# A change to a kernel

A Trainium2 kernel in Tile. Each change is traced through the code before it is run; then its result is given, and at the end why.

## The inputs

From the reference program:

~~~python
D_MODEL = 1024
BATCH = 1
SEQ = 1024
DEPTH = 1
DEC_BATCH = 8
DEC_SEQ = 16
PAST_LEN = 1024
CHUNK = 64
HEAD_DIM = 64
N_HEADS = D_MODEL // HEAD_DIM
N_HEADS_SB = N_HEADS // 2
N_HEADS_CB = N_HEADS - N_HEADS_SB
W_SB = N_HEADS_SB * HEAD_DIM
W_CB = N_HEADS_CB * HEAD_DIM
MIX_WIDTH = W_SB + W_CB
BAND_CHUNKS = 8
BAND = BAND_CHUNKS * CHUNK
REL_MAX = 128
D_FF = -(-8 * D_MODEL // (3 * 256)) * 256
PLE_DIM = 256
QBLOCK = 128
EPS = 1e-6
kernel_name = "hymba_stickbreak_chunkband_stream_step"
_drawn_inputs = setup_inputs
def setup_inputs(seed: int = 0) -> dict:
    key = jax.random.key(seed)
    ks = jax.random.split(key, 24)
    n = jax.random.normal
    f = jnp.float32
    lb = min(BAND, PAST_LEN)
    return {
        "x_prompt": n(ks[0], (BATCH, SEQ, D_MODEL), f),
        "x_sample": n(ks[1], (DEC_BATCH, DEC_SEQ, D_MODEL), f),
        "p_prompt": n(ks[2], (DEPTH, BATCH, SEQ, PLE_DIM), f),
        "p_sample": n(ks[3], (DEPTH, DEC_BATCH, DEC_SEQ, PLE_DIM), f),
        "cache_sb_k": n(ks[4], (DEPTH, DEC_BATCH, PAST_LEN, N_HEADS_SB, HEAD_DIM), f),
        "cache_sb_v": n(ks[5], (DEPTH, DEC_BATCH, PAST_LEN, N_HEADS_SB, HEAD_DIM), f),
        "cache_cb_k": n(ks[6], (DEPTH, DEC_BATCH, lb, N_HEADS_CB, HEAD_DIM), f),
        "cache_cb_v": n(ks[7], (DEPTH, DEC_BATCH, lb, N_HEADS_CB, HEAD_DIM), f),
        "g_mix": 1.0 + 0.05 * n(ks[8], (DEPTH, D_MODEL), f),
        "w_in": n(ks[9], (DEPTH, D_MODEL, 3 * MIX_WIDTH), f) * D_MODEL ** -0.5,
        "rel_table": 0.5 * n(ks[10], (DEPTH, 2 * REL_MAX + 1, N_HEADS_CB), f),
        "g_out_sb": 1.0 + 0.05 * n(ks[11], (DEPTH, W_SB), f),
        "g_out_cb": 1.0 + 0.05 * n(ks[12], (DEPTH, W_CB), f),
        "w_out": n(ks[13], (DEPTH, MIX_WIDTH, D_MODEL), f) * MIX_WIDTH ** -0.5,
        "g_ffn": 1.0 + 0.05 * n(ks[14], (DEPTH, D_MODEL), f),
        "w_gate": n(ks[15], (DEPTH, D_MODEL, D_FF), f) * D_MODEL ** -0.5,
        "w_up": n(ks[16], (DEPTH, D_MODEL, D_FF), f) * D_MODEL ** -0.5,
        "w_down": n(ks[17], (DEPTH, D_FF, D_MODEL), f) * D_FF ** -0.5,
        "g_ple": 1.0 + 0.05 * n(ks[18], (DEPTH, D_MODEL), f),
        "w_ple_gate": n(ks[19], (DEPTH, D_MODEL, D_MODEL), f) * D_MODEL ** -0.5,
        "w_ple_proj": n(ks[20], (DEPTH, PLE_DIM, D_MODEL), f) * PLE_DIM ** -0.5,
        "g_final": 1.0 + 0.05 * n(ks[21], (D_MODEL,), f),
    }
def setup_inputs(seed=0):
    import zlib
    import numpy as np
    out = dict(_drawn_inputs(seed))
    spreads = {}
    factors = {'g_ple': 21.545}
    for name, (base, spread) in spreads.items():
        noise = np.random.default_rng([zlib.crc32(name.encode()), seed]).standard_normal(out[name].shape)
        drawn = base * np.exp(spread * noise) if base else spread * noise
        out[name] = __import__('jax').numpy.asarray(drawn.astype(out[name].dtype))
    for name, factor in factors.items():
        out[name] = (out[name] * factor).astype(out[name].dtype)
    return out
~~~

## The kernel

This version passes the check below.

~~~python
from contextlib import ExitStack
from itertools import zip_longest
import numpy as np
import concourse.bacc as _bacc
import concourse.bass as bass
import concourse.tile as tile
from concourse import mybir
from concourse._compat import with_exitstack
from concourse.bass_utils import run_bass_kernel_spmd as _run
from concourse.masks import make_identity
F32 = mybir.dt.float32
F32R = mybir.dt.float32r
BF16 = mybir.dt.bfloat16
AF = mybir.ActivationFunctionType
ALU = mybir.AluOpType
AX = mybir.AxisListType
PSUM = bass.MemoryType.PSUM
DRAM = bass.MemoryType.DRAM
P = 128
D = 1024
KT = 8
NP = 8
NT = 9
HD = 64
DFF = 2816
EPS = 1e-6
NEG = -1e30
def interleave(main, side, ratio):
    due = 0.0
    for _ in main:
        due += ratio
        while due >= 1.0:
            due -= 1.0
            if next(side, "end") == "end":
                due = float("-inf")
    for _ in side:
        pass
@with_exitstack
def tile_hymba_step(
    ctx: ExitStack,
    tc: tile.TileContext,
    x_prompt: bass.AP,
    x_sample: bass.AP,
    p_prompt: bass.AP,
    p_sample: bass.AP,
    cache_sb_k: bass.AP,
    cache_sb_v: bass.AP,
    cache_cb_k: bass.AP,
    cache_cb_v: bass.AP,
    g_mix: bass.AP,
    w_in: bass.AP,
    rel: bass.AP,
    rel_new: bass.AP,
    g_out_sb: bass.AP,
    g_out_cb: bass.AP,
    w_out: bass.AP,
    g_ffn: bass.AP,
    w_gate: bass.AP,
    w_up: bass.AP,
    w_down: bass.AP,
    g_ple: bass.AP,
    w_ple_gate: bass.AP,
    w_ple_proj: bass.AP,
    g_final: bass.AP,
    consts: bass.AP,
    y_prompt: bass.AP,
    y_sample: bass.AP,
    sb_k_p: bass.AP,
    sb_v_p: bass.AP,
    cb_k_p: bass.AP,
    cb_v_p: bass.AP,
    sb_k_s: bass.AP,
    sb_v_s: bass.AP,
    cb_k_s: bass.AP,
    cb_v_s: bass.AP,
):
    nc = tc.nc
    V, A, G, T = nc.vector, nc.scalar, nc.gpsimd, nc.tensor
    cst = ctx.enter_context(tc.tile_pool(name="cst", bufs=1))
    dram = ctx.enter_context(tc.tile_pool(name="dram", bufs=1, space=DRAM))
    ident = cst.tile([P, P], F32, name="ident")
    make_identity(nc, ident)
    identb = cst.tile([P, P], BF16, name="identb")
    V.tensor_copy(identb, ident)
    maskb = cst.tile([P, P], BF16, name="maskb")
    G.memset(maskb, 0.0)
    G.affine_select(out=maskb, in_=maskb, pattern=[[-1, P]], compare_op=ALU.is_ge, fill=NEG, base=-1,
                    channel_multiplier=1)
    nhalf = cst.tile([P, 16], F32, name="nhalf")
    V.memset(nhalf, -0.5)
    twice = cst.tile([P, HD], F32, name="twice")
    V.tensor_copy(twice[0:HD], ident[0:HD, 0:HD])
    V.tensor_copy(twice[HD:P], ident[HD:P, HD:P])
    g_out = cst.tile([P, KT], F32, name="g_out")
    zero = cst.tile([P, P], F32, name="zero")
    V.memset(zero, 0.0)
    x_tok = [x_prompt[0, t * P : (t + 1) * P, :] for t in range(NP)] + [x_sample.rearrange("b i d -> (b i) d")]
    p_tok = [p_prompt[0, 0, t * P : (t + 1) * P, :] for t in range(NP)] + [
        p_sample[0].rearrange("b i d -> (b i) d")
    ]
    y_tok = [y_prompt[0, t * P : (t + 1) * P, :] for t in range(NP)] + [y_sample.rearrange("b i d -> (b i) d")]
    def mm3(out, ah, al, bh, bl, start, stop):
        T.matmul(out, lhsT=ah, rhs=bh, start=start, stop=False)
        T.matmul(out, lhsT=ah, rhs=bl, start=False, stop=False)
        T.matmul(out, lhsT=al, rhs=bh, start=False, stop=stop)
    def sub(eng, out, a, hi):
        eng.tensor_tensor(out, a, hi.bitcast(F32), op=ALU.subtract)
    def rstd_of(pool, ss, n, scale, tag):
        r = pool.tile([P, n], F32, name="r_" + tag, tag="r_" + tag)
        V.tensor_scalar(r[:, :n], ss, scale, EPS, op0=ALU.mult, op1=ALU.add)
        G.tensor_tensor(r[:, :n], r[:, :n], nhalf[:, :n], op=ALU.pow)
        return r
    def load_row(pool, src, tag):
        t_ = pool.tile([P, D], F32, name="row_" + tag, tag=tag)
        nc.sync.dma_start(t_, src.broadcast_to([P, D]))
        return t_
    class Chunks:
        def __init__(self, pool, pre, width, raws, pairs):
            self.pool, self.pre, self.width, self.raws, self.pairs = pool, pre, width, raws, pairs
        def raw(self, src, k, n):
            r = self.pool.tile([P, self.width], F32, name=self.pre + "raw", tag=self.pre + "raw", bufs=self.raws)
            v = r[:, : k * n].rearrange("p (k n) -> p k n", k=k)
            nc.sync.dma_start(v, src)
            return v
        def pair(self, k, n):
            out = []
            for part in ("hi", "lo"):
                t_ = self.pool.tile([P, self.width], F32R, name=self.pre + part, tag=self.pre + part, bufs=self.pairs)
                out.append(t_[:, : k * n].rearrange("p (k n) -> p k n", k=k))
            return out
        def parts(self, v, k, n, cuts, eng=None):
            h, l = self.pair(k, n)
            s = k // cuts
            for i in range(cuts):
                o = slice(i * s, (i + 1) * s)
                A.copy(h[:, o], v[:, o])
                sub(eng or G, l[:, o], v[:, o], h[:, o])
            return h, l
        def load(self, src, k, n, cuts=2):
            return self.parts(self.raw(src, k, n), k, n, cuts)
    def cols(w, c, n=256):
        return w[:, c * n : (c + 1) * n].rearrange("(k p) c -> p k c", p=P)
    class Transposed:
        def __init__(self):
            self.t = [[[None, None] for g in range(3)] for n in "hl"]
        def add(self, pool, half, name):
            for n in range(2):
                for g in range(3):
                    self.t[n][g][half] = pool.tile([P, KT // 2, 384], F32R, name=f"{name}{'hl'[n]}{g}{half}")
        def rows(self, g, k):
            return [self.t[n][g][k // 4][:, k % 4] for n in range(2)]
        def tok(self, t, k):
            g, o = divmod(t, 3)
            return [v[:, o * P : (o + 1) * P] for v in self.rows(g, k)]
        def dst(self, t, half):
            g, o = divmod(t, 3)
            return [self.t[n][g][half][:, :, o * P : (o + 1) * P] for n in range(2)]
    def transposed(pst, h, hT, t):
        for half in range(2):
            dh, dl = hT.dst(t, half)
            pt = pst.tile([P, 512], F32, name="pt", tag="T")
            for j in range(4):
                c = (half * 4 + j) * P
                T.transpose(pt[:, j * P : (j + 1) * P], h[:, c : c + P], ident)
            pv = pt.rearrange("p (k n) -> p k n", k=4)
            A.copy(dh, pv)
            sub(V, dl, pv, dh)
    def normed(pool, x, g_row, t, bufs=2):
        h = pool.tile([P, D], F32, name="hrow", tag="hrow", bufs=bufs)
        ss = pool.tile([P, 1], F32, name="ss", tag="ss")
        A.activation(h, x, AF.Square, accum_out=ss)
        r = rstd_of(pool, ss, 1, 1.0 / D, "n")
        V.scalar_tensor_tensor(h, x, r[:, 0:1], g_row, op0=ALU.mult, op1=ALU.mult)
        return h
    qkT = [[[dram.tile([4, P, NT * P], F32, name=f"{nm}T{g}{n}") for n in "hl"] for nm in "qk"] for g in range(2)]
    vhl = [dram.tile([2, NT * P, 512], F32, name=f"v{g}") for g in range(2)]
    mixp = [dram.tile([NP * P, P], F32, name=f"mixp{i}") for i in range(8)]
    proj = dram.tile([NT * P, D], F32, name="proj")
    mixs = [dram.tile([8 * P, HD], F32, name=f"mixs{i}") for i in range(2)]
    kv_prompt = {(0, 1): sb_k_p, (0, 2): sb_v_p, (1, 1): cb_k_p, (1, 2): cb_v_p}
    kv_sample = {(0, 1): sb_k_s, (0, 2): sb_v_s, (1, 1): cb_k_s, (1, 2): cb_v_s}
    def qkv_group(grp, ch, hT, stg, pso, pst):
        def parts(n, src, scale=1.0):
            hl = [stg.tile([P, 384], F32R, name=f"st{x}", tag=f"st{x}")[:, :n] for x in "hl"]
            if scale == 1.0:
                A.copy(hl[0], src)
                sub(V, hl[1], src, hl[0])
            else:
                A.activation(hl[0], src, AF.Copy, scale=scale)
                V.scalar_tensor_tensor(hl[1], src, scale, hl[0].bitcast(F32), op0=ALU.mult, op1=ALU.subtract)
            return [x.bitcast(F32) for x in hl]
        def transposed_out(w, c, g, hl):
            for x in range(2):
                nc.sync.dma_start(qkT[grp][w][x][c, :, g * 384 : (g + 1) * 384], hl[x])
        order = [(w, c) for w in (0, 1, 2) for c in range(2)]
        for i, (w, c) in enumerate(order):
                if i == 0:
                    nxt = ch.load(cols(w_in[0], (grp * 3 + w) * 2 + c), KT, 256, 4)
                wh, wl = nxt
                if i + 1 < len(order):
                    w2, c2 = order[i + 1]
                    nxt = ch.load(cols(w_in[0], (grp * 3 + w2) * 2 + c2), KT, 256, 2)
                if w == 0:
                    for pr in range(2):
                        m = slice(pr * P, (pr + 1) * P)
                        for g in range(3):
                            ps = pso.tile([P, 384], F32, name="ps", tag="O")
                            for k in range(KT):
                                mm3(ps, wh[:, k, m], wl[:, k, m], *hT.rows(g, k), k == 0, k == KT - 1)
                            transposed_out(0, c * 2 + pr, g, parts(384, ps, HD**-0.5))
                            yield
                    continue
                for g in range(3):
                    st = stg.tile([P, 3, 256], F32, name="st", tag="st", bufs=2)
                    for o in range(3):
                        ps = pso.tile([P, 256], F32, name="ps", tag="O")
                        for k in range(KT):
                            mm3(ps, *hT.tok(g * 3 + o, k), wh[:, k], wl[:, k], k == 0, k == KT - 1)
                        (V.tensor_copy if o % 2 else A.copy)(st[:, o], ps)
                        if o < 2:
                            yield
                    if w == 1:
                        for pr in range(2):
                            pt = pst.tile([P, 384], F32, name="pt", tag="T")
                            for o in range(3):
                                T.transpose(pt[:, o * P : (o + 1) * P], st[:, o, pr * P : (pr + 1) * P], ident)
                            transposed_out(1, c * 2 + pr, g, parts(384, pt))
                    else:
                        sv = stg.tile([P, 12, 2, HD], F32R, name="sv", tag="sv", bufs=1)
                        flat = st.rearrange("p t (h d) -> p (t h) d", d=HD)
                        A.copy(sv[:, :, 0, :], flat)
                        sub(G, sv[:, :, 1, :], flat, sv[:, :, 0, :])
                        nc.sync.dma_start(
                            vhl[grp][c, g * 384 : (g + 1) * 384, :].rearrange("(t p) n -> p t n", p=P),
                            sv.bitcast(F32).rearrange("p (t h) x d -> p t (h x d)", t=3),
                        )
                    first = 4 if grp else 0
                    ts_ = [t for t in range(g * 3, g * 3 + 3) if first <= t < NP]
                    if ts_:
                        lo, hi = ts_[0], ts_[-1] + 1
                        nc.sync.dma_start(
                            kv_prompt[grp, w][0, 0, (lo - first) * P : (hi - first) * P, c * 4 : c * 4 + 4, :]
                            .rearrange("(t p) h d -> p t (h d)", p=P),
                            st[:, lo - g * 3 : hi - g * 3],
                        )
                    if g == 2:
                        nc.sync.dma_start(
                            kv_sample[grp, w][0, :, :, c * 4 : c * 4 + 4, :].rearrange("b i h d -> (b i) (h d)"),
                            st[:, 2],
                        )
                    yield
    def decode(ch, dk):
        sel = dk.tile([P, 2, P], F32, name="sel")
        nc.sync.dma_start(sel, consts[:, 0:256].rearrange("p (a b) -> p a b", a=2))
        causal = dk.tile([P, 16], F32, name="causal")
        nc.sync.dma_start(causal, consts[:, 256:272])
        bias = dk.tile([P, 528], F32, name="bias")
        nc.sync.dma_start(bias, rel_new)
        new = {}
        def sample(grp, what):
            if what == "v":
                t_ = dk.tile([P, 2, 4, 2, HD], F32R, name="sv")
                nc.sync.dma_start(t_.bitcast(F32).rearrange("p c h x d -> p c (h x d)"),
                                  vhl[grp][:, NP * P :, :].rearrange("c p n -> p c n"))
                new[grp, what] = [t_[:, :, :, x, :] for x in range(2)]
                return
            for x in range(2):
                t_ = dk.tile([P, 4, P], F32R, name=f"s{what}{x}", tag=f"s{what}{x}")
                nc.sync.dma_start(t_.bitcast(F32), qkT[grp]["qk".index(what)][x][:, :, NP * P :].rearrange("c p n -> p c n"))
                new.setdefault((grp, what), []).append(t_)
        for what in "qk":
            sample(0, what)
        qbd = []
        for i in range(2):
            pair = [dk.tile([P, 4, P], F32R, name=f"qbd{i}{j}") for j in range(2)]
            for t_ in pair:
                G.tensor_copy(t_, zero.unsqueeze(1).broadcast_to([P, 4, P]))
            qbd.append(pair)
        yield
        nkc = [4, 2]
        batch = [{"grp": grp, "b": b} for grp in range(2) for b in range(8)]
        seq = []
        for n in range(17):
            ks = [("k", n, c) for c in range(nkc[batch[n]["grp"]])] if n < 16 else []
            vs = [("v", n - 1, c) for c in range(nkc[batch[n - 1]["grp"]])] if n else []
            for pieces in zip_longest(ks, vs):
                seq += [x for x in pieces if x]
        raws, split = {}, {}
        def fetch(i):
            kind, n, c = seq[i]
            grp, b = batch[n]["grp"], batch[n]["b"]
            src = ((cache_sb_k, cache_cb_k) if kind == "k" else (cache_sb_v, cache_cb_v))[grp]
            src = src[0, b, c * 256 : (c + 1) * 256]
            raws[i] = ch.raw(src.rearrange("(n p) h d -> p n (h d)", p=P), 2, 512)
        def prepare(i):
            kind, n, c = seq[i]
            st, raw = batch[n], raws.pop(i)
            grp, b = st["grp"], st["b"]
            last = c == nkc[grp] - 1
            if kind == "v":
                h, l = ch.parts(raw, 2, 512, 1)
                own = [st["wn"]] if last else []
                split[i] = h, l, flip([st["w"][:, n * P : (n + 1) * P] for n in (2 * c, 2 * c + 1)] + own)
                return
            if c == 0:
                qT = new[grp, "q"]
                q = st["q"] = qbd[n % 2]
                for part in range(2):
                    for half in range(2):
                        s = slice(half * 64, half * 64 + 64)
                        flat = q[part].rearrange("p a b -> p (a b)")[s]
                        dst = bass.AP(
                            tensor=flat.tensor,
                            offset=flat[:, half * 16 : half * 16 + 1].offset,
                            ap=[flat.ap[0], [160, 4], [1, 16]],
                        )
                        G.tensor_copy(dst, qT[part][s, :, b * 16 : b * 16 + 16].bitcast(F32))
                st["w"] = dk.tile([P, nkc[grp] * 256 + 16], F32, name="wdec", tag="w", bufs=2)
                st["mx"] = None
            nk = 272 if last else 256
            kh, kl = ch.pair(4, nk)
            for m in range(2):
                pt = ps["d"].tile([P, 512], F32, name="pt", tag="T")
                for pr in range(4):
                    T.transpose(pt[:, pr * P : (pr + 1) * P], raw[:, m, pr * P : (pr + 1) * P], ident)
                pv = pt.rearrange("p (k n) -> p k n", k=4)
                A.copy(kh[:, :, m * P : (m + 1) * P], pv)
                sub(V, kl[:, :, m * P : (m + 1) * P], pv, kh[:, :, m * P : (m + 1) * P])
            if last:
                kT = new[grp, "k"]
                G.tensor_copy(kh[:, :, 256:272], kT[0][:, :, b * 16 : b * 16 + 16].bitcast(F32))
                G.tensor_copy(kl[:, :, 256:272], kT[1][:, :, b * 16 : b * 16 + 16].bitcast(F32))
                if n == 7:
                    sample(1, "q")
                    sample(1, "k")
            split[i] = kh, kl, None
        def flip(srcs):
            pt = ps["d"].tile([P, 512], F32, name="pt", tag="T")
            for i, src in enumerate(srcs):
                T.transpose(pt[:, i * P : (i + 1) * P], src, ident)
            wt = dk.tile([P, 3, 2, P], F32R, name="wt", tag="wt", bufs=2)[:, : len(srcs)]
            wv = wt.rearrange("p n q (h x i) -> p (n q h) x i", h=4, x=2)
            pv = pt[:, : len(srcs) * P].rearrange("p (m i) -> p m i", i=16)
            A.copy(wv[:, :, 0, :], pv)
            sub(V, wv[:, :, 1, :], pv, wv[:, :, 0, :])
            return wt
        def scores(st, c, kh, kl):
            grp = st["grp"]
            nk = 272 if c == nkc[grp] - 1 else 256
            q, w = st["q"], st["w"][:, c * 256 : c * 256 + nk]
            sc = ps["s"].tile([P, 512], F32, name="sdec", tag="S")[:, :nk]
            for pr in range(4):
                mm3(sc, q[0][:, pr], q[1][:, pr], kh[:, pr], kl[:, pr], pr == 0, pr == 3)
            if grp == 0:
                A.activation(w, sc, AF.Sigmoid)
            else:
                mx = dk.tile([P, 1], F32, name="mx", tag="mx", bufs=4)
                V.tensor_tensor_reduce(w, sc, bias[:, c * 256 : c * 256 + nk], 1.0,
                                       -3e38 if st["mx"] is None else st["mx"], ALU.add, ALU.max, accum_out=mx)
                st["mx"] = mx
        def weights(st):
            n_old = nkc[st["grp"]] * 256
            n_all = n_old + 16
            if st["grp"] == 0:
                w = st["w"]
                G.tensor_tensor(w[:, n_old:], w[:, n_old:], causal, op=ALU.mult)
                keep = dk.tile([P, n_all], F32, name="keep", tag="keep", bufs=1)
                G.tensor_scalar(keep, w, -1.0, 1.0, op0=ALU.mult, op1=ALU.add)
                rev = keep[:, ::-1]
                V.tensor_tensor_scan(rev, rev, zero[:, 0:1].to_broadcast([P, n_all]), 1.0, op0=ALU.mult, op1=ALU.add)
                V.tensor_tensor(w[:, : n_all - 1], w[:, : n_all - 1], keep[:, 1:], op=ALU.mult)
                st["rs"] = None
            else:
                w, mx = st["w"], st["mx"]
                sm = dk.tile([P, 1], F32, name="sm", tag="sm", bufs=2)
                rs = dk.tile([P, 1], F32, name="rs", tag="rs", bufs=2)
                V.tensor_scalar(mx, mx, -1.0, None, op0=ALU.mult)
                A.activation(w, w, AF.Exp, bias=mx, accum_out=sm)
                V.reciprocal(rs, sm)
                st["rs"] = rs
            wn = dk.tile([P, P], F32, name="wn", tag="wn", bufs=2)
            G.tensor_copy(wn, zero[:, :P])
            b = st["b"]
            G.tensor_copy(wn[:, b * 16 : b * 16 + 16], st["w"][:, n_old:])
            st["wn"] = wn
        def outputs(st, c, vh, vl, wt):
            if c == 0:
                st["acc"] = ps["a"].tile([P, 2, 256], F32, name="acc", tag="A")
            acc, last = st["acc"], nkc[st["grp"]] - 1
            def add(wt_, vh_, vl_, first, last):
                for q in range(2):
                    s = wt_[:, q]
                    T.matmul(acc[:, q], lhsT=s, rhs=vh_[:, q], start=(first and q == 0), stop=False)
                    T.matmul(acc[:, q], lhsT=s, rhs=vl_[:, q], start=False, stop=(last and q == 1))
            for n in range(2):
                add(wt[:, n], *[v[:, n].rearrange("p (q c) -> p q c", q=2) for v in (vh, vl)], c == 0 and n == 0, False)
            if c == last:
                if st["b"] == 0:
                    sample(st["grp"], "v")
                add(wt[:, 2], *new[st["grp"], "v"], False, True)
        def finish(st):
            b, acc = st["b"], st["acc"]
            own = dk.tile([P, 2, 64], F32, name="own", tag="own", bufs=2)
            av = acc.rearrange("p q (h d) -> p q h d", h=4)
            for h in range(4):
                s = slice(h * 32, h * 32 + 32)
                (V.tensor_copy if h % 2 else A.copy)(own[s], av[s, :, h, :])
            po = ps["d"].tile([P, 64], F32, name="po", tag="T")
            for q in range(2):
                T.matmul(po, lhsT=sel[:, q], rhs=own[:, q], start=(q == 0), stop=(q == 1))
            ss = dk.tile([P, 1], F32, name="ssd", tag="ssd", bufs=2)
            on = dk.tile([P, 64], F32, name="on", tag="on", bufs=2)
            ow = dk.tile([P, 64], F32, name="ow", tag="ow", bufs=2)
            if st["rs"] is not None:
                V.tensor_scalar(on, po, st["rs"], None, op0=ALU.mult)
            else:
                V.tensor_copy(on, po)
            A.activation(ow, on, AF.Square, accum_out=ss)
            r = rstd_of(dk, ss, 1, 1.0 / HD, "d")
            V.tensor_scalar(ow, on, r[:, 0:1], None, op0=ALU.mult)
            nc.sync.dma_start(mixs[st["grp"]][b * P : (b + 1) * P, :], ow)
        fetch(0)
        fetch(1)
        prepare(0)
        for i, (kind, n, c) in enumerate(seq):
            if i + 2 < len(seq):
                fetch(i + 2)
            late = i + 1 < len(seq) and seq[i + 1][2] == 0 and kind == "k"
            if i + 1 < len(seq) and not late:
                prepare(i + 1)
            h, l, wt = split.pop(i)
            if kind == "k":
                scores(batch[n], c, h, l)
                if c == nkc[batch[n]["grp"]] - 1:
                    weights(batch[n])
            else:
                outputs(batch[n], c, h, l, wt)
                if c == nkc[batch[n]["grp"]] - 1:
                    finish(batch[n])
            if late:
                prepare(i + 1)
            yield
    def attention(ap_, ps, lag):
        def prepare(p8):
            grp, pr = divmod(p8, 4)
            st = {"pr": pr, "grp": grp}
            if grp:
                st["rs"] = ap_.tile([P, NP, 2], F32, name="rsum", tag="rsum", bufs=2)
            return st
        def head(st, hh):
            grp, pr = st["grp"], st["pr"]
            hs = slice(hh * 64, hh * 64 + 64)
            (qh, ql), (kh, kl) = [[qkT[grp][w][x][pr] for x in range(2)] for w in range(2)]
            hd = {}
            for nm, parts in (("qq", (ql, qh) if hh else (qh, ql)), ("kkh", (kh, kh))):
                t_ = ap_.tile([P, D], F32R, name=nm, tag=nm, bufs=2)
                for i in range(2):
                    nc.sync.dma_start(t_[i * 64 : i * 64 + 64].bitcast(F32), parts[i][hs, :D])
                hd[nm] = t_
            if hh == 0:
                st["kl"] = ap_.tile([P, D], F32R, name="kl", tag="kl", bufs=2)
                nc.sync.dma_start(st["kl"].bitcast(F32), kl[:, :D])
            hd["kl"], hd["qh"] = st["kl"][hs], hd["qq"][hs]
            vv = ap_.tile([P, NP, 2, HD], F32R, name="vv", tag="vv", bufs=2)
            hc = ((pr % 2) * 2 + hh) * P
            nc.sync.dma_start(
                vv.bitcast(F32).rearrange("p t x d -> p t (x d)"),
                vhl[grp][pr // 2, : NP * P, hc : hc + P].rearrange("(t p) n -> p t n", p=P),
            )
            hd["v"] = vv
            if st["grp"]:
                toep = ap_.tile([P, D], F32, name="toep", tag="keepa", bufs=3)[:, :640]
                nc.sync.dma_start(toep, rel[st["pr"] * 2 + hh])
                G.memset(toep[0:64, 576:640], NEG)
                G.memset(toep[64:128, 0:64], NEG)
                hd["toep"] = toep
            st[hh] = hd
        def scores(st, hh, t):
            grp, hd = st["grp"], st[hh]
            kb0 = max(0, t - 4) if grp else 0
            n = (t + 1 - kb0) * P
            w = ap_.tile([P, D], F32, name="w", tag="wa", bufs=lag + 1)[:, :n]
            cut = {5: 384, 6: 512, 7: 512, 8: 512}.get(n // P, n)
            qs = slice(t * P, (t + 1) * P)
            mx = None
            for lo, hi in ((0, cut), (cut, n)):
                if lo == hi:
                    break
                sc = ps["s"].tile([P, 512], F32, name="S", tag="S")[:, : hi - lo]
                kc = slice(kb0 * P + lo, kb0 * P + hi)
                diag = not grp and hi == n
                T.matmul(sc, lhsT=hd["qq"][:, qs], rhs=hd["kkh"][:, kc], start=True, stop=False)
                T.matmul(sc, lhsT=hd["qh"][:, qs], rhs=hd["kl"][:, kc], start=False, stop=not diag)
                if diag:
                    T.matmul(sc[:, hi - lo - P :], lhsT=identb, rhs=maskb, start=False, stop=True)
                if not grp:
                    A.activation(w[:, lo:hi], sc, AF.Sigmoid)
                else:
                    m = ap_.tile([P, 1], F32, name="mxp", tag="mxp", bufs=6)
                    V.tensor_tensor_reduce(w[:, lo:hi], sc, hd["toep"][:, 640 - n + lo : 640 - n + hi], 1.0,
                                           -3e38 if mx is None else mx, ALU.add, ALU.max, accum_out=m)
                    mx = m
            if not grp:
                keep = ap_.tile([P, D], F32, name="keep", tag="keepa", bufs=3)[:, :n]
                V.tensor_scalar(keep, w, -1.0, 1.0, op0=ALU.mult, op1=ALU.add)
                rev = keep[:, ::-1]
                V.tensor_tensor_scan(rev, rev, zero[:, 0:1].to_broadcast([P, n]), 1.0, op0=ALU.mult, op1=ALU.add)
                G.tensor_tensor(w[:, : n - 1], w[:, : n - 1], keep[:, 1:], op=ALU.mult)
            else:
                V.tensor_scalar(mx, mx, -1.0, None, op0=ALU.mult)
                A.activation(w, w, AF.Exp, bias=mx, accum_out=st["rs"][:, t, hh : hh + 1])
            return w
        def flip(st, hh, t, w):
            grp = st["grp"]
            g = t // 2
            kb0 = max(0, t - 4) if grp else 0
            base = max(0, 2 * g - 4) if grp else 0
            if t % 2 == 0:
                st["wt"] = [ap_.tile([P, 8, 256], F32R, name=f"wt{n}", tag=f"wta{n}", bufs=2) for n in "hl"]
            wth, wtl = st["wt"]
            nb = t + 1 - kb0
            for c0 in range(0, nb, 4):
                c1 = min(c0 + 4, nb)
                pt = ps["t"].tile([P, 512], F32, name="pt", tag="T")
                for c in range(c0, c1):
                    T.transpose(pt[:, (c - c0) * P : (c - c0 + 1) * P], w[:, c * P : (c + 1) * P], ident)
                pv = pt[:, : (c1 - c0) * P].rearrange("p (k n) -> p k n", n=P)
                ks = slice(kb0 + c0 - base, kb0 + c1 - base)
                qs = slice((t % 2) * P, (t % 2) * P + P)
                A.copy(wth[:, ks, qs], pv)
                sub(V, wtl[:, ks, qs], pv, wth[:, ks, qs])
            return st["wt"]
        def outputs(st, hh, g, wt):
            wth, wtl = wt
            grp = st["grp"]
            og, gq = divmod(g, 2)
            base = max(0, 2 * g - 4) if grp else 0
            nkb = 2 * g + 2 - base
            if gq == 0:
                st["po"] = ps["o"].tile([P, 512], F32, name="po", tag="O")
            po = st["po"]
            order = [2 * g] + [kb for kb in range(base, 2 * g + 2) if kb != 2 * g]
            for i, kb in enumerate(order):
                c0, c1 = 0, 256
                if kb == 2 * g + 1:
                    c0 = P
                if grp and kb == 2 * g - 4:
                    c1 = P
                vs = st[hh]["v"][:, kb].rearrange("p a d -> p (a d)")
                dst = po[:, gq * 256 + c0 : gq * 256 + c1]
                T.matmul(dst, lhsT=vs, rhs=wth[:, kb - base, c0:c1], start=(i == 0), stop=False)
                T.matmul(dst, lhsT=vs, rhs=wtl[:, kb - base, c0:c1], start=False, stop=(i == nkb - 1))
            if gq == 1:
                ob = ap_.tile([P, 512], F32, name="ob", tag="ob", bufs=3)
                A.copy(ob, po)
                st.setdefault(("ob", hh), []).append(ob)
        def finish(st, hh):
            pr, grp = st["pr"], st["grp"]
            pt = ps["t"].tile([P, 512], F32, name="pt", tag="T")
            for og, ob in enumerate(st.pop(("ob", hh))):
                for j in range(4):
                    o = (og * 4 + j) * HD
                    T.matmul(pt[:, o : o + HD], lhsT=ob[:, j * P : (j + 1) * P], rhs=twice, start=True, stop=True)
            osb = ap_.tile([P, NP, HD], F32, name="osb", tag="osb", bufs=1)
            A.copy(osb.rearrange("p t d -> p (t d)"), pt)
            sq = ap_.tile([P, NP, HD], F32, name="sq", tag="sq", bufs=1)
            A.activation(sq, osb, AF.Square)
            ss = ap_.tile([P, NP], F32, name="sso", tag="sso", bufs=2)
            V.tensor_reduce(ss, sq, axis=AX.X, op=ALU.add)
            if grp:
                rs = st["rs"][:, :, hh]
                V.reciprocal(rs, rs)
                V.tensor_tensor(ss, ss, rs, op=ALU.mult)
                V.tensor_tensor(ss, ss, rs, op=ALU.mult)
                r = rstd_of(ap_, ss, NP, 1.0 / HD, "o")
                G.tensor_tensor(r, r, rs, op=ALU.mult)
            else:
                r = rstd_of(ap_, ss, NP, 1.0 / HD, "o")
            if hh == 0:
                st["on"] = ap_.tile([P, NP, P], F32, name="on", tag="on", bufs=1)
            on = st["on"]
            G.tensor_tensor(on[:, :, hh * HD : hh * HD + HD], osb, r.unsqueeze(2).broadcast_to([P, NP, HD]), op=ALU.mult)
            if hh == 1:
                nc.sync.dma_start(mixp[grp * 4 + pr][:, :].rearrange("(t p) c -> p t c", p=P), on)
        def run(p8s):
            units = [(pr, hh, t) for pr in p8s for hh in range(2) for t in range(NP)]
            ws, wts = {}, {}
            for i in range(len(units) + lag + 2 + 2):
                if i < len(units):
                    pr, hh, t = units[i]
                    if t == 3:
                        if hh == 0:
                            head(st[pr], 1)
                        elif pr < 7:
                            st[pr + 1] = prepare(pr + 1)
                            head(st[pr + 1], 0)
                    ws[i] = scores(st[pr], hh, t)
                j = i - lag
                if 0 <= j < len(units):
                    pr, hh, t = units[j]
                    wts[j] = flip(st[pr], hh, t, ws.pop(j))
                k = j - 1
                if 0 <= k < len(units):
                    pr, hh, t = units[k]
                    wt = wts.pop(k)
                    if t % 2:
                        outputs(st[pr], hh, t // 2, wt)
                m = k - 2
                if 0 <= m < len(units) and units[m][2] == NP - 1:
                    finish(st[units[m][0]], units[m][1])
                yield
        st = {0: prepare(0)}
        head(st[0], 0)
        return run
    left, right = ExitStack(), ExitStack()
    ps = {}
    def pool(stack, name, side, bufs=1):
        return stack.enter_context(tc.tile_pool(name=name, bufs=bufs, side=side, reuse_waits="tile"))
    def banks(stack, side, **n):
        for k, m in n.items():
            ps[k] = stack.enter_context(
                tc.tile_pool(name=f"ps_{k}_{len(pool_names)}", bufs=m, space=PSUM, side=side, reuse_waits="tile")
            )
            pool_names.append(k)
    pool_names = []
    def advance(main, side, ratio, steps=None):
        due, n = 0.0, 0
        while steps is None or n < steps:
            if next(main, "end") == "end":
                break
            n += 1
            due += ratio
            while due >= 1.0:
                due -= 1.0
                next(side, None)
        return n
    banks(right, "right", d=2, a=1)
    banks(left, "left", t=2, o=2, s=1)
    ch = Chunks(pool(left, "w1", "left"), "w", 2048, 1, 2)
    hp = pool(left, "h1", "left")
    stg = pool(left, "stg", "left", 2)
    hT = Transposed()
    hT.add(hp, 0, "hT")
    hT.add(hp, 1, "hT")
    with tc.tile_pool(name="x1", bufs=2, side="right") as xp:
        for t in range(NT):
            x = xp.tile([P, D], F32, name="x", tag="x", bufs=4)
            nc.sync.dma_start(x, x_tok[t])
            if t == 0:
                g_row = load_row(xp, g_mix[0:1, :], "grow")
            transposed(ps["t"], normed(xp, x, g_row, t, 3), hT, t)
    for i, g in enumerate((g_out_sb, g_out_cb)):
        nc.sync.dma_start(g_out[:, i * 4 : i * 4 + 4], g.rearrange("o (k p) -> p (o k)", p=P))
    first = qkv_group(0, ch, hT, stg, ps["o"], ps["t"])
    for _ in range(32):
        next(first)
    dstack = ExitStack()
    dp = pool(dstack, "dA", "right")
    dec = decode(Chunks(dp, "d", 1088, 2, 2), dp)
    advance(first, dec, 0.6)
    advance(qkv_group(1, ch, hT, stg, ps["o"], ps["t"]), dec, 0.9)
    left.close()
    banks(left, "left", s=2, t=2, o=1)
    at = pool(left, "at", "left")
    att = attention(at, ps, 3)(range(8))
    pstack = ExitStack()
    pp = pool(pstack, "pp", "left", 2)
    def embed():
        wc = Chunks(pp, "p", 1024, 1, 2)
        wj = [wc.load(w_ple_proj[0][:, c * 512 : c * 512 + 512].rearrange("(k p) c -> p k c", p=P), 2, 512)
              for c in range(2)]
        for t in range(NT):
            pn = pp.tile([P, 256], F32, name="pn", tag="pn")
            nc.sync.dma_start(pn, p_tok[t])
            pt = ps["t"].tile([P, 512], F32, name="pt", tag="T")
            for j in range(2):
                T.transpose(pt[:, j * P : (j + 1) * P], pn[:, j * P : (j + 1) * P], ident)
            pT = [pp.tile([P, 2, P], F32R, name=f"pT{n}", tag=f"pT{n}") for n in "hl"]
            pv = pt[:, :256].rearrange("p (k n) -> p k n", k=2)
            A.copy(pT[0], pv)
            sub(V, pT[1], pv, pT[0])
            for c in range(2):
                ps_ = ps["s"].tile([P, 512], F32, name="pj", tag="S")
                for k in range(2):
                    mm3(ps_, pT[0][:, k], pT[1][:, k], wj[c][0][:, k], wj[c][1][:, k], k == 0, k == 1)
                o = pp.tile([P, 512], F32, name="pjo", tag="pjo", bufs=1)
                A.copy(o, ps_)
                nc.sync.dma_start(proj[t * P : (t + 1) * P, c * 512 : c * 512 + 512], o)
                yield
    def both(a, b, start, ratio):
        due = 0.0
        for n, _ in enumerate(a):
            yield
            if n < start:
                continue
            due += ratio
            while due >= 1.0:
                due -= 1.0
                next(b, None)
    pj = embed()
    advance(both(att, pj, 4, 0.5), dec, 0.4, 4 * 2 * NP)
    for _ in pj:
        pass
    pstack.close()
    advance(att, dec, 0.7, 48)
    for _ in dec:
        pass
    dstack.close()
    right.close()
    hT = Transposed()
    hT.add(pool(ctx, "h3", "right"), 0, "hU")
    xr = pool(ctx, "xr", "right")
    x1 = [xr.tile([P, D], F32, name=f"x1_{t}") for t in range(NT)]
    mp = pool(dstack, "mp", "right", 2)
    wp = Chunks(pool(dstack, "wA", "right"), "w", 1024, 1, 2)
    banks(dstack, "right", m=2)
    ms = [None]
    def mix(k):
        if k % 4 == 0:
            ms[0] = mp.tile([P, 512], F32, name="ms", tag="ms", bufs=1)
            for b in range(8):
                nc.sync.dma_start(ms[0][b * 16 : b * 16 + 16, :].rearrange("p (h d) -> p h d", h=8),
                                  mixs[k // 4][b * P : (b + 1) * P, :].rearrange("(h i) d -> i h d", h=8))
        for g in range(3):
            n = min(3, NP - g * 3)
            m = mp.tile([P, 3, P], F32, name="mixn", tag="mixn", bufs=3)
            nc.sync.dma_start(m[:, :n], mixp[k][g * 384 : g * 384 + n * P, :].rearrange("(t p) c -> p t c", p=P))
            pt = ps["m"].tile([P, 384], F32, name="pt", tag="M")
            for o in range(3):
                t = g * 3 + o
                src = m[:, o] if t < NP else ms[0][:, (k % 4) * P : (k % 4 + 1) * P]
                T.transpose(pt[:, o * P : (o + 1) * P], src, ident)
            h, l = hT.rows(g, k)
            gk = g_out[:, k : k + 1]
            A.activation(h, pt, AF.Copy, scale=gk)
            V.scalar_tensor_tensor(l, pt, gk, h.bitcast(F32), op0=ALU.mult, op1=ALU.subtract)
            yield
    def half_out():
        for k in range(4):
            yield from mix(k)
        for c in range(4):
            wh, wl = wp.load(w_out[0, :512, c * 256 : (c + 1) * 256].rearrange("(k p) c -> p k c", p=P), 4, 256)
            for t in range(NT):
                if c == 0:
                    nc.sync.dma_start(x1[t], x_tok[t])
                acc = ps["m"].tile([P, 256], F32, name="acc", tag="M")
                for k in range(4):
                    mm3(acc, *hT.tok(t, k), wh[:, k], wl[:, k], k == 0, k == 3)
                xs = x1[t][:, c * 256 : (c + 1) * 256]
                V.tensor_tensor(xs, xs, acc, op=ALU.add)
                yield
    side = half_out()
    advance(att, side, 1.5)
    left.close()
    hT.add(pool(ctx, "h3b", "left"), 1, "hU")
    gr = pool(ctx, "gr", "left")
    lstack = ExitStack()
    p3 = pool(lstack, "ph3", "left", 2)
    wo = Chunks(p3, "o", 1024, 1, 4)
    w_b = [
        wo.parts(wo.raw(w_out[0, 512:, c * 256 : c * 256 + 256].rearrange("(k p) c -> p k c", p=P), 4, 256), 4, 256, 1, V)
        for c in range(4)
    ]
    for k in range(4, 8):
        for _ in mix(k):
            next(side, None)
    for _ in side:
        pass
    dstack.close()
    ch = Chunks(pool(ctx, "w3", "right"), "w", 2048, 2, 2)
    ps_o = ctx.enter_context(tc.tile_pool(name="p3o", bufs=4, space=PSUM, reuse_waits="tile"))
    ps_t = ctx.enter_context(tc.tile_pool(name="p3t", bufs=2, space=PSUM, reuse_waits="tile"))
    g_row = load_row(gr, g_ffn[0:1, :], "grow")
    nxt = ch.load(cols(w_gate[0], 0), KT, 256)
    for t in range(NT):
        for half in range(2):
            acc = ps_o.tile([P, 512], F32, name="acc", tag="O")
            for c in range(2):
                wh, wl = w_b[half * 2 + c]
                for k in range(4):
                    mm3(acc[:, c * 256 : c * 256 + 256], *hT.tok(t, 4 + k), wh[:, k], wl[:, k], k == 0, k == 3)
            xs = x1[t][:, half * 512 : half * 512 + 512]
            V.tensor_tensor(xs, xs, acc, op=ALU.add)
        transposed(ps_t, normed(p3, x1[t], g_row, t), hT, t)
    lstack.close()
    with tc.tile_pool(name="ph4", bufs=2) as p4:
        def gated(cf, w, sg, ready=None):
            wh, wl = ready or ch.load(cols((w_gate, w_up)[w][0], cf), KT, 256)
            if w == 0:
                out = (p4.tile([P, 2, NT * P], F32, name="sg", tag="sg", bufs=1),)
            else:
                out = tuple(p4.tile([P, 2, NT * P], F32R, name=f"act{n}", tag=f"act{n}", bufs=1) for n in "hl")
            for f, g in ((0, 0), (0, 1), (1, 0), (1, 1), (0, 2), (1, 2)):
                    ps = ps_o.tile([P, 384], F32, name="ps", tag="O")
                    for k in range(KT):
                        mm3(ps, wh[:, k, f * P : (f + 1) * P], wl[:, k, f * P : (f + 1) * P], *hT.rows(g, k),
                            k == 0, k == KT - 1)
                    s = slice(g * 384, (g + 1) * 384)
                    t_ = p4.tile([P, 384], F32, name="tmp", tag="tmp")
                    if w == 0:
                        A.activation(t_, ps, AF.Sigmoid)
                        V.tensor_tensor(out[0][:, f, s], t_, ps, op=ALU.mult)
                    else:
                        V.tensor_tensor(t_, sg[:, f, s], ps, op=ALU.mult)
                        A.copy(out[0][:, f, s], t_)
                        sub(G, out[1][:, f, s], t_, out[0][:, f, s])
            return out
        def down(cf, act, last=None):
            wh, wl = ch.load(w_down[0, cf * 256 : (cf + 1) * 256, :].rearrange("(f p) c -> p f c", p=P), 2, D)
            for t in range(NT):
                s = slice(t * P, (t + 1) * P)
                for half in range(2):
                    o = slice(half * 512, half * 512 + 512)
                    ps = ps_o.tile([P, 512], F32, name="ps", tag="O")
                    for f in range(2):
                        mm3(ps, act[0][:, f, s], act[1][:, f, s], wh[:, f, o], wl[:, f, o], f == 0, f == 1)
                    V.tensor_tensor(x1[t][:, o], x1[t][:, o], ps, op=ALU.add)
                if last:
                    last(t)
        ncf = DFF // 256
        act = None
        for cf in range(ncf + 1):
            sg = gated(cf, 0, None, nxt if cf == 0 else None)[0] if cf < ncf else None
            if act is not None:
                if cf == ncf:
                    g_row = load_row(gr, g_ple[0:1, :], "grow")
                    down(cf - 1, act, lambda t: transposed(ps_t, normed(p4, x1[t], g_row, t), hT, t))
                else:
                    down(cf - 1, act)
            if cf < ncf:
                act = gated(cf, 1, sg)
    with tc.tile_pool(name="ph5", bufs=2) as p5:
        gf_row = load_row(gr, g_final[0:1, :], "grow")
        for c in range(4):
            wh, wl = ch.load(cols(w_ple_gate[0], c), KT, 256, 2)
            o = slice(c * 256, (c + 1) * 256)
            for t in range(NT):
                pj = p5.tile([P, 256], F32, name="pj", tag="pj", bufs=4)
                nc.sync.dma_start(pj, proj[t * P : (t + 1) * P, o])
                ps = ps_o.tile([P, 256], F32, name="ps", tag="O")
                for k in range(KT):
                    mm3(ps, *hT.tok(t, k), wh[:, k], wl[:, k], k == 0, k == KT - 1)
                sg = p5.tile([P, 256], F32, name="sgp", tag="sgp")
                A.activation(sg, ps, AF.Sigmoid)
                V.tensor_tensor(sg, sg, pj, op=ALU.mult)
                G.tensor_tensor(x1[t][:, o], x1[t][:, o], sg, op=ALU.add)
                if c == 3:
                    nc.sync.dma_start(y_tok[t], normed(p5, x1[t], gf_row, t))
INPUTS = (
    "x_prompt", "x_sample", "p_prompt", "p_sample", "cache_sb_k", "cache_sb_v", "cache_cb_k", "cache_cb_v",
    "g_mix", "w_in", "rel_table", "g_out_sb", "g_out_cb", "w_out", "g_ffn", "w_gate", "w_up", "w_down",
    "g_ple", "w_ple_gate", "w_ple_proj", "g_final",
)
OUT_SHAPES = (
    (1, 1024, 1024), (8, 16, 1024),
    (1, 1, 1024, 8, 64), (1, 1, 1024, 8, 64), (1, 1, 512, 8, 64), (1, 1, 512, 8, 64),
    (1, 8, 16, 8, 64), (1, 8, 16, 8, 64), (1, 8, 16, 8, 64), (1, 8, 16, 8, 64),
)
def _consts():
    c = np.zeros((P, 272), np.float32)
    for h in range(4):
        for x in range(2):
            for i in range(16):
                for q in range(2):
                    c[h * 32 + x * 16 + i, q * P + (q * 4 + h) * 16 + i] = 1.0
    for h in range(8):
        for i in range(16):
            c[h * 16 + i, 256 : 256 + i] = 1.0
    return c
def kernel(**inputs):
    arrays = {}
    for n in INPUTS:
        a = np.ascontiguousarray(np.asarray(inputs[n]))
        if n == "rel_table":
            a = np.pad(a[0, ::-1, :].T, ((0, 0), (639 - 128, 0)), mode="edge")
            a = np.ascontiguousarray(np.lib.stride_tricks.sliding_window_view(a, 640, axis=1)[:, 127::-1])
        elif n == "g_final":
            a = a.reshape(1, D)
        arrays[n] = a
        if n == "rel_table":
            arrays["rel_new"] = np.ascontiguousarray(a[:, :16, :528].reshape(P, 528))
    arrays["consts"] = _consts()
    nc = _bacc.Bacc("TRN2", target_bir_lowering=False, num_devices=1)
    aps = {
        n: nc.dram_tensor(f"in_{n}", a.shape, mybir.dt.from_np(a.dtype), kind="ExternalInput").ap()
        for n, a in arrays.items()
    }
    outs = [
        nc.dram_tensor(f"out_{i}", s, F32, kind="ExternalOutput").ap() for i, s in enumerate(OUT_SHAPES)
    ]
    with tile.TileContext(nc, schedule_with_timeline_sim=True) as tc:
        tile_hymba_step(tc, *aps.values(), *outs)
    r = _run(nc, [{f"in_{n}": a for n, a in arrays.items()}], core_ids=[0])
    return tuple(r.results[0][f"out_{i}"] for i in range(len(OUT_SHAPES)))
~~~

## The check

Each version is built for the chip and then run in the instruction-level simulator with its race detector on. The run must end, and the outputs must be finite and agree with the reference within bounds. A version can fail by a data race, a semaphore race, a deadlock, NaN or inf, wrong values, a read of memory that it has not written, or a refusal by the build. The simulator fills memory that was never written with NaN and refuses most reads of bytes that still belong to an earlier tile. Tile gives a tile its slot at its first write; tiles of one tag take their slots in the order in which the code first writes them, while other ready work may be reordered; a deadlock over slots is found when the kernel is built. The race detector takes semaphore waits and drains, with what follows from them, as order. Queue order serves between TensorE's matmuls and transposes, except in the row-tile case below; on another engine it does not order a compute instruction's write after an earlier compute instruction's read, whatever the distance. It also counts as data races, when nothing orders them, two engines on one PSUM bank and 32-partition quadrant, reads included; two matmuls from different row tiles of one tiling mode into one bank and quadrant; and two Pool instructions in which different Q7 cores both read or both write the same 16 partitions, the cores being counted from each operand's start partition. A wait on an engine's compute instruction covers its earlier compute instructions. Most reads of SBUF or PSUM bytes last written under another tensor's name are refused, padding included.

## Change 1, to the kernel above

~~~diff
--- before.py
+++ after.py
@@ -25,6 +25,7 @@
 DFF = 2816
 EPS = 1e-6
 NEG = -1e30
+N0, R0, R1, R2, R3 = 32, 0.5, 2.0, 0.4, 0.7
 def interleave(main, side, ratio):
     due = 0.0
     for _ in main:
@@ -192,7 +193,7 @@
         def transposed_out(w, c, g, hl):
             for x in range(2):
                 nc.sync.dma_start(qkT[grp][w][x][c, :, g * 384 : (g + 1) * 384], hl[x])
-        order = [(w, c) for w in (0, 1, 2) for c in range(2)]
+        order = [(w, c) for w in (1, 0, 2) for c in range(2)]
         for i, (w, c) in enumerate(order):
                 if i == 0:
                     nxt = ch.load(cols(w_in[0], (grp * 3 + w) * 2 + c), KT, 256, 4)
@@ -649,16 +650,16 @@
             if t == 0:
                 g_row = load_row(xp, g_mix[0:1, :], "grow")
             transposed(ps["t"], normed(xp, x, g_row, t, 3), hT, t)
-    for i, g in enumerate((g_out_sb, g_out_cb)):
-        nc.sync.dma_start(g_out[:, i * 4 : i * 4 + 4], g.rearrange("o (k p) -> p (o k)", p=P))
     first = qkv_group(0, ch, hT, stg, ps["o"], ps["t"])
-    for _ in range(32):
+    for _ in range(N0):
         next(first)
     dstack = ExitStack()
     dp = pool(dstack, "dA", "right")
     dec = decode(Chunks(dp, "d", 1088, 2, 2), dp)
-    advance(first, dec, 0.6)
-    advance(qkv_group(1, ch, hT, stg, ps["o"], ps["t"]), dec, 0.9)
+    advance(first, dec, R0)
+    for i, g in enumerate((g_out_sb, g_out_cb)):
+        nc.sync.dma_start(g_out[:, i * 4 : i * 4 + 4], g.rearrange("o (k p) -> p (o k)", p=P))
+    advance(qkv_group(1, ch, hT, stg, ps["o"], ps["t"]), dec, R1)
     left.close()
     banks(left, "left", s=2, t=2, o=1)
     at = pool(left, "at", "left")
@@ -698,11 +699,11 @@
                 due -= 1.0
                 next(b, None)
     pj = embed()
-    advance(both(att, pj, 4, 0.5), dec, 0.4, 4 * 2 * NP)
+    advance(both(att, pj, 4, 0.5), dec, R2, 4 * 2 * NP)
     for _ in pj:
         pass
     pstack.close()
-    advance(att, dec, 0.7, 48)
+    advance(att, dec, R3, 48)
     for _ in dec:
         pass
     dstack.close()
~~~

### Trace

1. The diff in order.
   - Hunk 1 adds the constants N0=32, R0=0.5, R1=2.0, R2=0.4, R3=0.7.
   - Hunk 2 changes `order` in `qkv_group` from w = 0,1,2 to w = 1,0,2. This touches the order of writes to the DRAM tiles `qkT[grp][w]`, the loads through `ch`, and the tags `st`, `sth`, `stl`.
   - Hunk 3 moves the two DMAs that fill `g_out` to after the first `advance`. It changes the decode rate beside group 0 from 0.6 to 0.5 and beside group 1 from 0.9 to 2.0.
   - Hunk 4 passes R2 and R3, the same 0.4 and 0.7 as before.

2. Hunk 1 adds only module names. None is reassigned in the printed code: `R0` and `R1` do not collide with `r`, `rs` or `rows`. Nothing further hangs on it.

3. Hunk 2, yield counts.
   - For w == 0 each c yields 2 pr x 3 g = 6 times, so 12 in all.
   - For w == 1 each g yields after o=0 and o=1 and once at its end, so 3 x 3 = 9 per c and 18 in all. w == 2 gives 18 likewise.
   - The total is 48. The new order makes k steps 1-18, q steps 19-30 and v steps 31-48. The old order made q steps 1-12 and k steps 13-30.

4. Hunk 2, loads. At i=0, `ch.load(cols(w_in[0], (grp * 3 + w) * 2 + c), KT, 256, 4)` takes w=1, column block 2 for group 0. At i=1, w=1 c=1 is used while (0,0) is prefetched. `wh, wl = nxt` is bound before the prefetch, and each stage holds one pair while the next fills, with two pairs available. Shapes do not change. The last trip is (2,1) with no prefetch. The weights used always match the (w,c) loaded, because both come from `order`.

5. Group 0 against decode: does the first decode step read only written q and k? `for _ in range(N0)` runs 32 steps, past step 30, so all of `qkT[0]` is stored in program order before `decode` starts. `sample(0, "q")` and `sample(0, "k")` therefore have writers for every column in 1024:1152.

6. Decode steps beside group 0: 16 main steps remain at 0.5, giving 8 decode nexts. The first next runs the setup to its bare `yield`. Iteration i of the `seq` loop is next number i + 2.

7. Layout of `seq`. For n=0 there are four k entries, indices 0-3. For n=1..7 there are eight entries each, k and v alternating: n=1 covers 4-11 and n=7 covers 52-59. So (v,0,3) is index 11, next 13. The `vhl[0]` sample read falls there, after the 8 nexts of group 0, when group 0 has run all 48 steps. That read is covered.

8. Group 1's q and k: `if n == 7: sample(1, "q"); sample(1, "k")` runs inside `prepare` when c == 3.
   - (k,7,3) is index 4 + 48 + 6 = 58. It is prepared in iteration 57, since `late` needs `seq[i + 1][2] == 0` and here that entry is 3.
   - Iteration 57 is next 59.

9. When does next 59 come? After m main steps of group 1 the decode total is 8 + 2m. At m=25 it is 58, so next 59 runs right after main step 26. Previously the totals were 9 and then 43, or 52 in all, so the read came after group 1 had finished.

10. State of `qkT[1]` after step 26. The k part finished at step 18, so `sample(1, "k")` is covered. The q part has had steps 19-26: c=0 complete (chunks 0 and 1), then c=1, pr=0 with g=0 and g=1, which are chunk 2, columns 0:768. Chunk 2 columns 768:1152 come at step 27 and chunk 3 comes at steps 28-30. The sample reads `qkT[grp]["qk".index(what)][x][:, :, NP * P :]`, all four chunks, columns 1024:1152. Chunks 2 and 3 there have no earlier writer.

11. Could Tile order the later write ahead of this read? Dependencies follow the traced order, so the read takes no wait on a write traced after it. The later `transposed_out` becomes a write after a read and waits for the sample DMA. The read therefore gets unwritten DRAM on every schedule, and it is ordered against the later write rather than racing with it. This is a certain fault.

12. Group 1's v: the read is `sample(st["grp"], "v")` in `outputs` for b == 0 at the last c.
    - n=8 has two k and four v entries, indices 60-65. n=9 covers 66-69, with (v,8,1) at 69, which is next 71.
    - 8 + 2·31 = 70, so next 71 runs after main step 32.
    - Step 32 is the second v yield, after o=1 of c=0, g=0. The first `nc.sync.dma_start(vhl[grp][c, ...` is in step 33.
    - So `vhl[1]` is read with no write to it at all. How the builder words that is not in the printed code, but the kind of fault is the same.

13. The moved `g_out` loads: the only reader is `gk = g_out[:, k : k + 1]` in `mix`, traced long afterwards. All 8 columns are written by i=0 and i=1. This closes.

14. The rest of decode at the higher rate: `ps["s"]`, `ps["d"]` and `ps["a"]` exist in both phases, and `scores` looks `ps["s"]` up at each call. The total of 104 nexts before `left.close()` leaves no PSUM tile of the left stack in use, since `acc` lives in the right pool `a` and each `sdec` is consumed within its step. Reduced rates later are harmless, because `for _ in dec` drains what remains.

15. Weighing. Two reads come before their writes in program order: the q sample of group 1 at decode next 59 (chunks 2 and 3) and the v sample of group 1 at next 71 (the whole tile). Both hold on every schedule. NaN would follow only from the data fetched by these reads, so the read of never-written memory is met first. A race or a deadlock has no footing, since each later write waits for the read and the traced order is itself executable. The forecast is a failure by a read of memory that was never written.

Verdict before the run: it reads memory that it has not written, or goes out of bounds (chance of passing: 3 in 100).

### Result

The version produced NaN or inf.

~~~text
NonfiniteError: qT1h_84 has 32768 nan elements, 50%
~~~

## Trying a fix

Step 10 found it: `qT1h` is `qkT[1][0][0]`, and the `sample(1, "q")` slice holds 4 x 128 x 128 = 65536 elements. Chunks 2 and 3, unwritten there, are the 32768, 50%. R1=2.0 set it off; step 12's `vhl[1]` read is the same slip and bounds R1 tighter.

~~~diff
--- before.py
+++ after.py
@@ -26,5 +26,5 @@
 EPS = 1e-6
 NEG = -1e30
-N0, R0, R1, R2, R3 = 32, 0.5, 2.0, 0.4, 0.7
+N0, R0, R1, R2, R3 = 32, 0.5, 1.25, 0.4, 0.7
 def interleave(main, side, ratio):
     due = 0.0
~~~

At 1.25, next 59 follows main step 41, past q's last store in step 30. After step 47 the total is 66 and after step 48 it is 68, so next 71 falls beside attention, after `vhl[1]` is complete. Space and tile sizes stay as they were; `for _ in dec` drains the rest. The remaining risk is a slot deadlock or a race from the changed interleaving, which looks small. Chance of passing: 88 in 100.

The patched version passed the check.

The run confirms that `R1` = 1.25 cures the fault: both group 1 samples now follow their stores (not run on a chip). It gives up part of the rate change, 2.0 down to 1.25, still above 0.9. The forecast's "`for _ in dec` drains the rest" is false: 68 plus 25 nexts at `R2` leave 4 of the 97 yields, which the `R3` advance uses up. No run tested the `vhl[1]` case alone.

## Why change 1 failed

The deciding rule comes from the code and the message: a read traced before the write of the same bytes gets no wait on that write, and unwritten memory holds NaN. Before the change, the rate 0.9 gave 52 nexts by the end of group 1, so both of its samples were traced later.

A chip would be harmed: the DMA would fetch whatever DRAM held there as group 1's queries. That follows from the code; not run.

The trace in hindsight. The trace had the right cause, but the predicted kind of failure was wrong. Steps 9 and 10 decided it; recounted, they hold.

Step 15 is false in "the read of never-written memory is met first": the check reported NaN in `qT1h_84`, not a refused read. Step 14 is false in "Reduced rates later": `R2` and `R3` are 0.4 and 0.7, as before. Nor would anything remain for `for _ in dec` to drain: `seq` has 96 entries, so decode yields 97 times, and the 104 nexts before `left.close()` exhaust it.

Step 12's second fault, the early read of `vhl[1]`, also recounts correctly, but the run stopped before showing it, and the patched version lacks it. Step 12 left open how the builder words that case; the NaN count comes from the simulator, so the build had not refused it.

To carry over. When the rate between two interleaved generators or the order inside one changes, count at which step of the producer each consumer read of a shared tile is traced, and check that every chunk and column it reads was stored by then.
